# A change to a kernel

A Trainium2 kernel in raw Bass. Each change is traced through the code before it is run; then its result is given, and at the end why.

## The inputs

From the reference program:

~~~python
D_MODEL = 2048
BATCH = 1
SEQ = 256
DEPTH = 2
GRID_W = 64
D_MIX = D_MODEL
N_MIXERS = 4
D_GROUP = D_MIX // N_MIXERS
HEAD_DIM = 64
N_NA_HEADS = D_GROUP // HEAD_DIM
N_RET_HEADS = D_GROUP // HEAD_DIM
N_FFT_GROUPS = 4
FFT_GROUP_DIM = D_GROUP // N_FFT_GROUPS
NA_KH_MAX = 8
NA_KW = 16
RET_CHUNK = 128
CONV_WIDTH = 31
ROPE_BASE = 10000.0
EPS = 1e-6
N_IN_PIECES = 13
D_IN = N_IN_PIECES * D_GROUP
CTX_LEN = 256
N_MIXERS_2 = 2
N_POOL_LAYERS = (DEPTH + N_MIXERS_2 - 1) // N_MIXERS_2
N_MLA_LAYERS = DEPTH // N_MIXERS_2
POOL_WIDTH = D_MODEL
POOL_GROUPS = 4
POOL_GROUP_DIM = POOL_WIDTH // POOL_GROUPS
POOL_WINDOWS = (2, 4, 8, 16)
MLA_HEADS = 16
Q_LORA_RANK = 512
KV_LORA_RANK = 512
QK_NOPE_DIM = 128
QK_ROPE_DIM = 64
V_HEAD_DIM = 128
MLA_WIDTH = MLA_HEADS * V_HEAD_DIM
MLA_IN_WIDTH = Q_LORA_RANK + KV_LORA_RANK + QK_ROPE_DIM + MLA_WIDTH
MLA_SCALE = (QK_NOPE_DIM + QK_ROPE_DIM) ** -0.5
Q_BLOCK = 128
NORM_EPS = 1e-6
_drawn_inputs = setup_inputs
def setup_inputs(seed=0):
    out = dict(first_inputs(seed))
    for name, value in second_inputs(seed + 1).items():
        if name != "x":
            out[name + "_2"] = value
    return out
def setup_inputs(seed=0):
    import zlib
    import numpy as np
    out = dict(_drawn_inputs(seed))
    spreads = {}
    factors = {'norm_g': 8.0,
     'b_ada': 5.537,
     'na_rel_bias': 8.0,
     'conv_b': 8.0,
     'conv_ln_g': 8.0,
     'conv_ln_b': 8.0,
     'final_g': 29.602,
     'ada_b_2': 11.691,
     'pool_b_grp_2': 42.521,
     'mla_q_norm_2': 10.513,
     'post_norm_2': 3.232,
     'pool_scale_2': 4.172,
     'mla_kv_norm_2': 3.258}
    for name, (base, spread) in spreads.items():
        noise = np.random.default_rng([zlib.crc32(name.encode()), seed]).standard_normal(out[name].shape)
        drawn = base * np.exp(spread * noise) if base else spread * noise
        out[name] = __import__('jax').numpy.asarray(drawn.astype(out[name].dtype))
    for name, factor in factors.items():
        out[name] = (out[name] * factor).astype(out[name].dtype)
    return out
~~~

## The kernel

This version passes the check below. Parts that the changes do not touch are left out, as marked.

~~~python
from contextlib import ExitStack
import numpy as np
import concourse.bass as bass
from concourse import mybir
F32 = mybir.dt.float32
F32R = mybir.dt.float32r
ALU = mybir.AluOpType
ACT = mybir.ActivationFunctionType
AX_X = mybir.AxisListType.X
ds = bass.ds
P = 128
D = 2048
KT = D // P
SEQ = 256
TT = SEQ // P
DEPTH = 2
GRP = 512
NCH = GRP // P
HEADS = 8
HD = 64
GRID_W = 64
NA_KW = 16
TAB_R, TAB_C = 15, 31
TAPS = 31
HALO = TAPS // 2
PADDED = SEQ + 2 * HALO
EPS = 1e-6
MASKED = -1.0e30
RING = 4
SLOT_K = 2
BLK = KT // SLOT_K
ADA_W = 1024
ADA_SLOTS = KT
ADA_RING = 3
PIECES = [("na_q", 2, 1), ("na_k", 3, 1), ("na_v", 4, 0), ("ret_q", 6, 1), ("ret_k", 7, 1), ("ret_v", 8, 0),
          ("fft_x", 0, 0), ("cv_a", 10, 1), ("cv_b", 11, 1), ("na_g", 5, 1), ("cv_g", 12, 1), ("fft_g", 1, 1),
          ("ret_g", 9, 1)]
LINKS = 2 * 8 + 8 + 4 + 1
NAMES = [p[0] for p in PIECES]
NP_ = len(PIECES)
NFIN = 5
SMALL_STEP = 2 * NP_
OUT_STEP = SMALL_STEP + 1
STEPS = OUT_STEP + 2 * (D // GRP)
# ... lines 45 to 51 stand in the diff
for name_, n_ in [("c", 16), ("c2", 16), ("cctx", 16), ("norm_g", 32), ("pre", 32), ("b_ada", 192),
                  ("final_g", 16), ("post", 32), ("conv_b", 8), ("ln_g", 8), ("ln_b", 8), ("conv_w", 248),
                  ("b_grp", 16), ("p_scale", 16), ("q_norm", 4), ("kv_norm", 4), ("logit", 32)]:
    COLS[name_] = NCOL
    NCOL += n_
CUR = {}
CURW = 0
for name_, base_, per_, shift_, n_ in [("conv_w", "conv_w", 124, 0, 124), ("conv_b", "conv_b", 4, 0, 4),
                                       ("ln_g", "ln_g", 4, 0, 4), ("ln_b", "ln_b", 4, 0, 4),
                                       ("b_gate", "b_ada", 48, 32, 16), ("b_next", "b_ada", 48, 48, 32),
                                       ("norm_next", "norm_g", 16, 16, 16), ("lgam", None, 16, 0, 16),
                                       ("c_next", None, 16, 0, 16)]:
    CUR[name_] = (CURW, base_, per_, shift_, n_)
    CURW += n_
CTX = 256
ALL = SEQ + CTX
AT = ALL // P
POOL_WINDOWS = (2, 4, 8, 16)
MLA_HEADS = 16
PAIRS = MLA_HEADS // 2
NOPE, ROPE, VD = 128, 64, 128
LORA = 512
UQ_W = 2 * (NOPE + ROPE)
UKV_W = 2 * (NOPE + VD)
MLA_SCALE = float((NOPE + ROPE) ** -0.5)
POOL_STAGES = [s for g in range(4) for s in (("u", g, 8, 6), ("gate", g, 8, 8), ("grp", g, 2, 2))]
POOL_STAGES += [("out", q, 8, 8) for q in range(4)]
MLA_STAGES = [("ckv", 0, 8, 8), ("cq", 0, 8, 8), ("kr", 0, 2, 2), ("g", 0, 8, 8), ("g", 1, 8, 6), ("g", 2, 8, 0),
              ("g", 3, 8, 0)]
POOL0 = DEPTH * SLOTS_A
MLA0 = POOL0 + sum(s[2] for s in POOL_STAGES)
PAIR0 = MLA0 + sum(s[2] for s in MLA_STAGES)
MLA_OUT0 = PAIR0 + 4 * PAIRS
ADA_POOL0 = (4 + 6 * DEPTH) * ADA_SLOTS
ADA_MLA0 = ADA_POOL0 + 6 * ADA_SLOTS
# ... lines 87 to 113 left out
def pack(parts):
# ... lines 115 to 118 left out
    return at, np.ascontiguousarray(np.concatenate(list(parts.values()), 1).astype(np.float32))
# ... lines 120 to 145 left out
def program(nc, x, w_in, w_small, w_out, ada_w, cols_d, rel_d, tab_d, ctx_in, pool_in, pool_grp, pool_out, mla_in,
            mla_uq, mla_ukv, mla_out, pool_tab_d, rope_tab_d, x_save, out):
    TAB, _ = shape_tables()
    TABW = tab_d.shape[1]
    with ExitStack() as ctx:
# ... lines 151 to 157 left out
        ada_raw = sb("ada_raw", [P, ADA_RING, ADA_W])
# ... lines 159 to 174 left out
        nv = sb("nv", [P, TT * GRP], where=phase_a)
        rq = sb("rq", [P, NCH * SEQ], where=phase_a)
        rk = sb("rk", [P, NCH * SEQ], where=phase_a)
        rv = sb("rv", [P, TT * GRP], where=phase_a)
# ... lines 179 to 217 left out
        x2 = xs[:, :].rearrange("p (t n) -> p t n", t=TT)
# ... lines 219 to 265 left out
        ada_landed = [sem(f"ada_landed{r}") for r in range(ADA_RING)]
        ada_used = sem("ada_used")
        ada_cols = sem("ada_cols")
        ada_read = sem("ada_read")
# ... lines 270 to 283 left out
        ft_uv, ft_uv_sb, ft_y, ft_hi, ft_lo = (sem("ft_" + n) for n in ("uv", "uv_sb", "y", "hi", "lo"))
# ... lines 285 to 288 left out
        o_hi, o_lo = sem("o_hi"), sem("o_lo")
        x_back = sem("x_back")
        dg_ok, row_ps, row_ok = sem("dg_ok"), sem("row_ps"), sem("row_ok")
        mod_ok, rot, halo, na_sum, gated, dch_l = (sem(n) for n in ("mod_ok", "rot", "halo", "na_sum", "gated", "dch_l"))
        cur_ok = sem("cur_ok")
        res_ok, x_saved = sem("res_ok"), sem("x_saved")
        fin_n, fin_x, stored = sem("fin_n"), sem("fin_x"), sem("stored")
# ... lines 296 to 311 left out
        def layer_slots():
            for _, piece, _ in PIECES:
                for s in range(BLK):
                    yield "in", piece * GRP, s
# ... lines 316 to 318 left out
            for q in range(D // GRP):
                for s in OUT_ORDER:
                    yield "out", q * GRP, s
        @block.sync
        def _(sp):
# ... lines 324 to 329 left out
            with sp.Fori(0, DEPTH) as l:
                for g, (kind, at, s) in enumerate(layer_slots()):
                    if not (at == 0 and s == 0 and kind != "small"):
                        sp.wait_ge(w_lo, l * SLOTS_A + g + 1)
                    if kind == "in":
                        src = w_in_v[:, ds(l, 1), SLOT_K * s:SLOT_K * s + SLOT_K, at:at + GRP]
                    elif kind == "small":
                        src = small_v[:, ds(l, 1), NCH * at + SLOT_K * s:NCH * at + SLOT_K * s + SLOT_K, :]
                    else:
                        src = out_v[:, ds(l, 1), SLOT_K * s:SLOT_K * s + SLOT_K, at:at + GRP]
# ... lines 340 to 354 left out
            for kind, i, n, _ in POOL_STAGES:
                for s in range(n):
                    k = slice(SLOT_K * s, SLOT_K * s + SLOT_K)
                    at = i * GRP + (D if kind == "gate" else 0)
                    load(g, pgr[i, :, k, :] if kind == "grp" else (pout if kind == "out" else pin)[:, k, at:at + GRP])
                    g += 1
            for kind, i, n, _ in MLA_STAGES:
                for s in range(n):
                    k = slice(SLOT_K * s, SLOT_K * s + SLOT_K)
# ... lines 364 to 369 left out
                    else:
                        at = {"cq": 0, "ckv": LORA, "g": 2 * LORA + ROPE + i * GRP}[kind]
                        load(g, min_[:, k, at:at + GRP])
# ... lines 373 to 383 left out
            for q in range(4):
                for s in range(BLK):
                    load(g, mout[:, SLOT_K * s:SLOT_K * s + SLOT_K, q * GRP:(q + 1) * GRP])
                    g += 1
        @block.gpsimd
        def _(pool):
            pool.memset(ones[:, :], 1.0).then_inc(set_up, 1)
            pool.memset(ada_acc[:, :, :], 0.0).then_inc(w_lo, RING)
            pool.memset(small[:, :], 0.0).then_inc(w_used, RING)
            pool.memset(mod[:, :, :], 0.0).then_inc(ada_used, ADA_RING)
            pool.memset(csil[:, :, :], 0.0).then_inc(set_up, 1)
            pool.wait_ge(w_lo, RING)
            pool.wait_ge(w_used, RING)
            pool.wait_ge(ada_used, ADA_RING)
            pool.memset(ones[:, :], 1.0).then_inc(set_up, 1)
            pool.dma_start(x2, x.rearrange("(t p) n -> p t n", p=P)).then_inc(x_in, 16)
            pool.dma_start(x_save, x).then_inc(stored, 16)
            ada_v = ada_w.rearrange("l (k p) n -> p (l k) n", p=P)
            def ada_load(i, l, piece, k, count):
                pool.wait_ge(ada_used, count + 1)
                pool.dma_start(ada_raw[:, i % ADA_RING, :].unsqueeze(1),
                               ada_v[:, ds(l * KT + k, 1), piece * ADA_W:(piece + 1) * ADA_W]
                               ).then_inc(ada_landed[i % ADA_RING], 16)
            for i in range(4 * ADA_SLOTS):
                ada_load(i, 0, i // ADA_SLOTS, i % ADA_SLOTS, i)
            pool.wait_ge(stored, 16)
            for l in range(DEPTH):
                if l:
                    pool.wait_ge(cv_lo, l)
                for h in range(HEADS):
                    for par in range(2):
                        src = bass.AP(rel_d.tensor,
# ... lines 416 to 422 stand in the diff
                    ada_load(n, lay, piece, i % ADA_SLOTS, n)
                pool.wait_ge(o_lo, l * 8 + 8)
                pool.wait_ge(stored, 16 + 64 * l)
                pool.dma_start(x2, x_save.rearrange("(t p) n -> p t n", p=P)).then_inc(x_back, 16)
                for q in range(4):
                    pool.wait_ge(res_ok, l * 4 + q + 1)
                    pool.dma_start(x_save.rearrange("(t p) n -> p t n", p=P)[:, :, q * GRP:(q + 1) * GRP],
                                   x2[:, :, q * GRP:(q + 1) * GRP]).then_inc(stored, 16)
            pool.wait_ge(fin_x, 4)
            pool.wait_ge(stored, 16 + 64 * DEPTH)
            save_v, ctx_v = (a.rearrange("(t p) n -> p t n", p=P) for a in (x_save, ctx_in))
            pool.dma_start(save_v, x2).then_inc(stored, 16)
            pool.wait_ge(stored, 32 + 64 * DEPTH)
            pool.wait_ge(row_ok, 4 * DEPTH + 4)
            pool.dma_start(x4[:, 0:TT, :], save_v).then_inc(b_in, 16)
            pool.dma_start(x4[:, TT:AT, :], ctx_v).then_inc(b_in, 16)
            pool.dma_start(ptab[:, :], pool_tab_d).then_inc(b_in, 16)
            pool.dma_start(pid[:, :], rope_tab_d[:, 2 * SEQ + P:2 * SEQ + 2 * P]).then_inc(b_in, 16)
            for i in range(6 * ADA_SLOTS):
                j = i // ADA_SLOTS
                ada_load(ADA_POOL0 + i, *((2, 4 + j) if j < 2 else (3, j - 2)), i % ADA_SLOTS, ADA_POOL0 + i)
            pool.wait_ge(p_sc, 1)
            for q in range(4):
                if q:
                    pool.wait_ge(t_add, 4 * q)
                a = slice(q * GRP, (q + 1) * GRP)
                pool.dma_start(ub[:, 0:TT, :], save_v[:, :, a]).then_inc(t_x, 16)
                pool.dma_start(ub[:, TT:AT, :], ctx_v[:, :, a]).then_inc(t_x, 16)
            pool.wait_ge(t_add, 16)
            pool.dma_start(save_v, x4[:, 0:TT, :]).then_inc(t_save, 16)
            pool.dma_start(rtab[:, :], rope_tab_d).then_inc(t_save, 16)
            for i in range(2 * ADA_SLOTS):
                n = ADA_MLA0 + i
                ada_load(n, 3, 4 + i // ADA_SLOTS, i % ADA_SLOTS, n)
            pool.wait_ge(p_olo, 16)
            pool.dma_start(x4[:, 0:TT, :], save_v).then_inc(x_back, 16)
            pool.wait_ge(t_add, 16 + 8)
            pool.dma_start(out.rearrange("(t p) n -> p t n", p=P), x4[:, 0:TT, :]).then_inc(stored, 16)
            pool.wait_ge(stored, 48 + 64 * DEPTH)
        @block.tensor
        def _(pe):
# ... lines 464 to 467 left out
            def slot(g, count, turned, bank0, k0, first, last, act_h, act_l):
                r = g % RING
                pe.wait_ge(w_lo, count + RING + 1)
                for kk in range(SLOT_K):
                    a, z = first and kk == 0, last and kk == SLOT_K - 1
                    k = k0 + kk
                    if turned:
                        for j in range(NCH):
                            w = slice(kk * 512 + j * P, kk * 512 + (j + 1) * P)
                            mm = mm3(ps[:, bank0 + j // 2, (j % 2) * SEQ:(j % 2 + 1) * SEQ], wh[:, r, w], wl[:, r, w],
                                     act_h[:, k, :], act_l[:, k, :], a and j % 2 == 0, z)
                    else:
                        w = slice(kk * 512, (kk + 1) * 512)
                        for t in range(TT):
                            tk = slice(t * P, (t + 1) * P)
                            mm = mm3(ps[:, bank0 + t, :], act_h[:, k, tk], act_l[:, k, tk], wh[:, r, w], wl[:, r, w],
                                     a, z)
                mm.then_inc(w_used, 1)
            def ada_columns(n, bank_=7):
                pe.wait_ge(ada_used, (n + 1) * ADA_SLOTS + ADA_RING)
                if not (isinstance(n, int) and n == 0):
                    pe.wait_ge(ada_read, n)
                for v in range(2):
                    for j in range(8):
                        c = 256 + v * 8 + j
                        mm = pe.matmul(ps[:, bank_, c:c + 1], ada_acc[:, v, j * P:(j + 1) * P], ones[:, 0:1],
                                       start=True, stop=True)
                mm.then_inc(ada_cols, 1)
            pe.wait_ge(set_up, 3)
            pe.wait_ge(consts_in, 32)
            for n in range(4):
                ada_columns(n)
            with pe.Fori(0, DEPTH) as l:
                pe.wait_ge(xn_ok, l + 1)
                for n in range(8):
                    if n == 0:
                        pe.wait_ge(ada_read, l * 6 + 4)
                    for kk in range(2):
                        for t in range(TT):
                            k = 2 * n + kk
# ... lines 508 to 513 stand in the diff
                        pe.wait_ge(na_pt, l * HEADS + h + 1)
                        if h >= 2 and h % 2 == 0:
                            pe.wait_ge(na_out, l * 4 + h // 2)
                        lo = 64 * (h % 2)
                        for kt in range(TT):
                            mm = pe.matmul(ps[lo:lo + 64, 6, 0:SEQ], nv_[:, kt, h * HD:(h + 1) * HD],
                                           ptr[:, h % 2, kt * SEQ:(kt + 1) * SEQ], start=kt == 0, stop=kt == TT - 1)
                        mm.then_inc(na_pv, 1)
                    h = t - NA0 - 1
                    if 0 <= h < HEADS:
                        pe.wait_ge(na_probs, l * HEADS + h + 1)
                        if h:
                            pe.wait_ge(na_pt, l * HEADS + h)
                        for kt in range(TT):
                            for i in range(TT):
                                mm = pe.transpose(ps[:, 5, kt * SEQ + i * P:kt * SEQ + (i + 1) * P],
                                                  sp_[:, h % 2, i * SEQ + kt * P:i * SEQ + (kt + 1) * P], ident)
                        mm.then_inc(na_turned, 1)
                    h = t - NA0
                    if 0 <= h < HEADS:
                        if h == 0:
                            pe.wait_ge(piece_out, l * NP_ + 3)
                        else:
                            pe.wait_ge(na_biased, l * HEADS + h)
                        lo = 64 * (h % 2)
                        q_, k_ = chunks(nq), chunks(nk)
                        for i in range(TT):
                            mm = pe.matmul(ps[:, 4, i * SEQ:(i + 1) * SEQ],
                                           q_[lo:lo + 64, h // 2, i * P:(i + 1) * P],
                                           k_[lo:lo + 64, h // 2, :], start=True, stop=True)
                        mm.then_inc(na_scores, 1)
                    h = t - RET0 - 2
                    if 0 <= h < HEADS and h % 2:
                        pe.wait_ge(rt_sq, l * 4 + h // 2 + 1)
                        if h > 1:
                            pe.wait_ge(rt_var, l * 4 + h // 2)
                        pe.matmul(ps[:, 5, 0:SEQ], tb("head_mean"), sq_t, start=True, stop=True).then_inc(rt_ssq, 1)
                    h = t - RET0 - 1
                    if 0 <= h < HEADS:
                        pe.wait_ge(rt_p, l * HEADS + h + 1)
                        if h >= 2 and h % 2 == 0:
                            pe.wait_ge(rt_out, l * 4 + h // 2)
                        if h == 0:
                            pe.wait_ge(na_out, l * 4 + 4)
                        lo = 64 * (h % 2)
                        for kt in range(TT):
                            mm = pe.matmul(ps[lo:lo + 64, 6, 0:SEQ], rv_[:, kt, h * HD:(h + 1) * HD],
                                           rp[:, h % 2, kt * SEQ:(kt + 1) * SEQ], start=kt == 0, stop=kt == TT - 1)
                        mm.then_inc(rt_pv, 1)
                    h = t - RET0
                    if 0 <= h < HEADS:
                        if h == 0:
                            pe.wait_ge(piece_fin, l * NFIN + 2)
                            pe.wait_ge(piece_out, l * NP_ + 6)
                        else:
                            pe.wait_ge(rt_p, l * HEADS + h)
                        lo = 64 * (h % 2)
                        q_, k_ = chunks(rq), chunks(rk)
                        for j in range(TT):
                            mm = pe.matmul(ps[:, 4, j * SEQ:(j + 1) * SEQ],
# ... lines 574 to 592 stand in the diff
                                           start=kt == 0, stop=kt == TT - 1)
# ... lines 594 to 608 stand in the diff
                    if t == LN0 + 1:
                        pe.wait_ge(cv_sq, l + 1)
                        for c in range(NCH):
                            mm = pe.matmul(ps[:, 7, 0:SEQ], ones[:, :], chunks(gt)[:, c, :], start=c == 0,
                                           stop=c == NCH - 1)
                        mm.then_inc(cv_var, 1)
                for t in range(2 * NP_):
                    mixers(t)
                    p, turned = t // 2, PIECES[t // 2][2]
                    if t % 2 == 0:
                        if p == 0:
                            pe.wait_ge(ht_ok, l * 8 + 4)
                        if p >= 2:
                            pe.wait_ge(piece_out, l * NP_ + p - 1)
                    for i in range(RING):
                        g = t * RING + i
                        s = g % BLK
                        if p == 0:
                            pe.wait_ge(h_lo, l * 8 + s + 1)
                        slot(g, l * SLOTS_A + g, turned, 2 * (p % 2), SLOT_K * s, s == 0, s == BLK - 1, hh, hl)
                mixers(SMALL_STEP)
                pe.wait_ge(piece_out, l * NP_ + 12)
                for i in range(RING):
                    g = SMALL_STEP * RING + i
                    m, s = i // 2, i % 2
                    if i == 0:
                        pe.wait_ge(ft_lo, l * NCH + NCH)
                    if i == 2:
                        pe.wait_ge(cv_lo, l + 1)
                        pe.wait_ge(rt_var, l * 4 + 4)
                        pe.wait_ge(rt_p, l * 8 + 8)
                    slot(g, l * SLOTS_A + g, True, 2 + 2 * m, SLOT_K * s, s == 0, s == 1,
                         chunks(sh if m else yh), chunks(sl if m else yl))
                for q in range(4):
# ... lines 643 to 648 stand in the diff
                    elif q == 1:
                        pe.wait_ge(small_mul, l * 2 + 1)
                    else:
                        pe.wait_ge(res_ok, l * 4 + q - 1)
# ... lines 653 to 658 stand in the diff
            pe.wait_ge(fin_n, 1)
            for q in range(4):
                pe.wait_ge(dg_ok, 4 * DEPTH + q + 1)
                pe.wait_ge(row_ok, 4 * DEPTH + q)
                pe.matmul(ps[:, 7, :], ones[:, :], diag, start=True, stop=True).then_inc(row_ps, 1)
            def turn_x(n):
                pe.wait_ge(b_xn, n + 1)
                for k in range(KT):
                    if k >= 8:
                        pe.wait_ge(b_ht, n * KT + k - 7)
                    for t in range(AT):
                        mm = pe.transpose(ps[:, k % 8, t * P:(t + 1) * P], x4[:, t, k * P:(k + 1) * P],
                                          idm if n else pid[:, :])
                    mm.then_inc(b_T, 1)
            def slot_T(g, bank0, k0, first, last, ah, al, n, chunks_=NCH, per=1):
                r = g % RING
                pe.wait_ge(w_lo, g + RING + 1)
                for kk in range(SLOT_K):
                    a, z = first and kk == 0, last and kk == SLOT_K - 1
                    for j in range(chunks_):
                        w = slice(kk * 512 + j * P, kk * 512 + (j + 1) * P)
                        b, c = bank0 + j // per, (j % per) * n
                        mm = mm3(ps[:, b, c:c + n], wh[:, r, w], wl[:, r, w], ah[:, k0 + kk, 0:n], al[:, k0 + kk, 0:n],
                                 a and j % per == 0, z)
                mm.then_inc(w_used, 1)
            def slot_N(g, bank0, k0, first, last, ah, al, tiles_):
                r = g % RING
                pe.wait_ge(w_lo, g + RING + 1)
                for kk in range(SLOT_K):
                    w = slice(kk * 512, (kk + 1) * 512)
                    for t in range(tiles_):
                        tk = slice(t * P, (t + 1) * P)
# ... lines 691 to 695 left out
            for kind, i, n, _ in POOL_STAGES:
                if kind == "u" and i == 0:
                    pe.wait_ge(b_ht, KT - 4)
                elif kind == "u":
                    ada_columns(15 + i, 0)
                    pe.wait_ge(ada_read, 16 + i)
# ... lines 702 to 717 left out
                elif i == 0:
                    ada_columns(19, 0)
                    pe.wait_ge(ada_read, 20)
                elif i == 1:
                    pe.wait_ge(p_grp, 16)
                else:
                    pe.wait_ge(p_y, i - 1)
                    if i == 2:
                        ada_columns(20, 0)
                        pe.wait_ge(ada_read, 21)
# ... lines 728 to 744 left out
            ada_columns(21, 0)
# ... lines 746 to 755 left out
            for kind, i, n, _ in MLA_STAGES:
# ... lines 757 to 760 left out
                elif kind == "kr":
                    ada_columns(22)
                    pe.wait_ge(ada_read, 23)
# ... lines 764 to 777 left out
                elif i == 2:
                    pe.wait_ge(m_n, 3)
                    ada_columns(23)
# ... lines 781 to 783 left out
                for s in range(n):
# ... lines 785 to 788 left out
                    elif kind == "kr":
                        r = g % RING
                        pe.wait_ge(w_lo, g + RING + 1)
                        for kk in range(8):
                            w = slice(kk * P, (kk + 1) * P)
# ... lines 794 to 800 left out
            def proj_q(p, r0):
                for s in range(2):
                    r = (r0 + s) % RING
                    pe.wait_ge(w_lo, p * 4 + (PAIR0 + s + RING + 1))
                    for kk in range(SLOT_K):
                        a, z = s == 0 and kk == 0, s == 1 and kk == 1
                        k = 2 * s + kk
                        for j in range(3):
                            w = slice(kk * UQ_W + j * P, kk * UQ_W + (j + 1) * P)
# ... lines 810 to 813 left out
            def proj_kv(p, r0, s):
# ... lines 815 to 817 left out
                for kk in range(SLOT_K):
# ... lines 819 to 823 left out
                    for t in range(AT):
                        tk = slice(t * P, (t + 1) * P)
# ... lines 826 to 882 left out
            pe.wait_ge(ada_read, 24)
# ... lines 884 to 909 left out
        def _(act):
# ... lines 911 to 932 left out
            with act.Fori(0, DEPTH) as l:
                base = l * SLOTS_A
                act.wait_ge(ada_read, l * 6 + 4)
                for t in range(TT):
                    act.activation(bank(4 * t, 4), x2[:, t, :], ACT.Square,
# ... lines 938 to 940 left out
                act.wait_ge(stored, l * 64 + 16)
                act.activation(x2[:, 0, :], x2[:, 0, :], ACT.Copy, scale=small[:, 44:45])
                act.activation(x2[:, 1, :], x2[:, 1, :], ACT.Copy, scale=small[:, 45:46]).then_inc(xn_ok, 1)
# ... lines 944 to 983 left out
                def mixers(t):
# ... lines 985 to 1013 left out
                    g = (t - FFT0) // 2
                    if 0 <= g < NCH and (t - FFT0) % 2 == 0:
# ... lines 1016 to 1031 left out
                for t in range(STEPS):
                    his(t, base, l * STEPS)
                    if 2 <= t <= SMALL_STEP and t % 2 == 0:
                        pieces_out(t)
                    mixers(t)
# ... lines 1037 to 1045 left out
                    if t >= OUT_STEP and (t - OUT_STEP) % 2 == 0:
                        q = (t - OUT_STEP) // 2
                        act.wait_ge(row_ps, l * 4 + q + 1)
                        if q:
                            act.wait_ge(res_ok, l * 4 + q)
                        act.activation(row, ps[:, 7, :], ACT.Copy).then_inc(row_ok, 1)
                act.wait_ge(res_ok, l * 4 + 4)
            for t in range(TT):
                act.activation(bank(4 * t, 4), x2[:, t, :], ACT.Square,
# ... lines 1055 to 1057 left out
            act.wait_ge(stored, 64 * DEPTH + 16)
            act.activation(x2[:, 0, :], x2[:, 0, :], ACT.Copy, scale=small[:, 44:45])
            act.activation(x2[:, 1, :], x2[:, 1, :], ACT.Copy, scale=small[:, 45:46]).then_inc(fin_n, 1)
            for q in range(4):
# ... lines 1062 to 1064 left out
                act.activation(row, ps[:, 7, :], ACT.Copy).then_inc(row_ok, 1)
# ... lines 1066 to 1095 left out
            act.wait_ge(row_ok, 4 * DEPTH + 4)
            norm_tokens(0)
            def pool_extras(kind, i):
# ... lines 1099 to 1114 left out
                elif kind == "out":
                    q = i - 1
                    act.wait_ge(p_olo, 8)
                    y_out(q, bank4(4 * (q % 2), 4), x4[:, :, q * GRP:(q + 1) * GRP], 24, q, AT)
# ... lines 1119 to 1223 left out
            def mla_out_extras(q):
# ... lines 1225 to 1230 left out
                else:
                    y_out(4 + q - 1, bank4(4 + 2 * ((q - 1) % 2), 2), ym[:, :, (q - 1) * GRP:q * GRP], 40, q - 1, TT)
# ... lines 1233 to 1246 left out
        def _(dve):
# ... lines 1248 to 1262 left out
            def ada_result(n, kind, half, bias, norm, bank_=7):
# ... lines 1264 to 1267 left out
                ins.then_inc(ada_read, 1)
                if kind == 1:
                    dve.wait_ge(ada_read, n + 1)
# ... lines 1271 to 1286 left out
            for n in range(4):
# ... lines 1288 to 1290 left out
                for k in range(ADA_SLOTS):
                    i = n * ADA_SLOTS + k
                    if k:
                        dve.wait_ge(ada_used, i + ADA_RING)
                    ada_slot(i, i % ADA_RING, 16 * (i // ADA_RING + 1), k, 1, csil[:, 0, :])
            ada_result(3, 1, 1, cl("b_ada", 24, 8), cl("norm_g", 8, 8))
            def residual(l, q):
                dve.wait_ge(w_used, l * SLOTS_A + (OUT_STEP + 2 * q + 2) * RING + RING)
                dve.wait_ge(row_ok, l * 4 + q + 1)
                if q == 0:
                    dve.wait_ge(x_back, l * 16 + 16)
                y = bank(2 * (q % 2), 2).rearrange("p (t n) -> p t n", t=TT)
                g_ = gt[:, :].rearrange("p (t n) -> p t n", t=TT)
                if q:
                    dve.wait_ge(res_ok, l * 4 + q)
                dve.tensor_tensor(g_, y, bc(row, TT), ALU.mult).then_inc(gated, 1)
                dve.wait_ge(gated, l * 4 + q + 1)
                m = x2[:, :, q * GRP:(q + 1) * GRP]
                dve.tensor_tensor(m, m, g_, ALU.add).then_inc(res_ok, 1)
# ... lines 1310 to 1323 left out
            with dve.Fori(0, DEPTH) as l:
# ... lines 1325 to 1364 left out
                    elif name == "ret_k":
                        rotate(rk, 1)
                    elif name == "cv_b":
                        m = u[:, :, HALO:HALO + SEQ]
                        dve.tensor_tensor(m, m, chunks(gt), ALU.mult).then_inc(piece_fin, 1)
                    elif name == "na_g":
                        dve.wait_ge(na_out, l * 4 + 4)
                        m = o[:, 4:8, :]
                        dve.tensor_tensor(m, m, chunks(gt), ALU.mult).then_inc(piece_fin, 1)
                    elif name == "ret_g":
                        dve.wait_ge(rt_done, l * 4 + 4)
                        m = o[:, 8:12, :]
                        dve.tensor_tensor(m, m, chunks(gt), ALU.mult).then_inc(piece_fin, 1)
                    elif name == "cv_a":
                        dve.wait_ge(na_biased, l * HEADS + HEADS)
                        dve.memset(u[:, :, 0:HALO], 0.0)
                        dve.memset(u[:, :, HALO + SEQ:PADDED], 0.0).then_inc(halo, 1)
                def convolve(first, last):
                    for i in range(first, last):
                        tap, c = i // NCH, i % NCH
                        w_ = cu("conv_w", c * TAPS + tap)
                        if i == 0:
                            dve.wait_ge(halo, l + 1)
                            dve.wait_ge(piece_fin, l * NFIN + 3)
                        if tap == 0:
                            b_ = cu("conv_b", c)
                            ins = dve.tensor_scalar(yc[:, c, :], u[:, c, 0:SEQ], w_, b_, ALU.mult, ALU.add)
                        else:
                            dve.wait_ge(cv_tap, l * (TAPS * NCH) + i - NCH + 1)
                            ins = dve.scalar_tensor_tensor(yc[:, c, :], u[:, c, tap:tap + SEQ], w_, yc[:, c, :],
# ... lines 1395 to 1402 stand in the diff
                        else:
                            kind, half = (j - 2) // 2, j % 2
                            ada_result(n, kind, half,
                                       cu("b_next", 16 * kind + 8 * half, 8), cu("norm_next", 8 * half, 8))
                    h = t - NA0
                    if 0 <= h < HEADS:
                        if h == 0:
                            dve.wait_ge(slab_in, l * 256 + 256)
                        sl_ = slab_v[:, h, :, ::-1]
                        link_l(dve.tensor_tensor(bm[:, :].rearrange("p (e c) -> p e c", e=6), sl_,
                                                 bc(tb("mask"), 6), ALU.add))
                        dve.wait_ge(na_scores, l * HEADS + h + 1)
                        if h >= 2:
                            dve.wait_ge(na_turned, l * HEADS + h - 1)
                        for i in range(TT):
                            e = (2 - 2 * i) * GRID_W
                            dve.tensor_tensor(sp_[:, h % 2, i * SEQ:(i + 1) * SEQ], ps[:, 4, i * SEQ:(i + 1) * SEQ],
                                              bm[:, e:e + SEQ], ALU.add).then_inc(na_sum, 1)
                        dve.wait_ge(na_sum, l * 2 * HEADS + 2 * h + 2)
                        dve.tensor_reduce(small[:, 46:48], tiles(sp_[:, h % 2, :]), AX_X, ALU.max,
                                          negate=True).then_inc(na_biased, 1)
                    h = t - RET0
                    if 0 <= h < HEADS:
                        f_, b_ = cu("lgam", h), cu("lgam", HEADS + h)
                        link_l(dve.tensor_scalar(dec[:, :], tb("lag_f"), f_, None, ALU.mult))
                        dve.scalar_tensor_tensor(dec[:, :], tb("lag_b"), b_, dec[:, :], ALU.mult,
                                                 ALU.add).then_inc(rt_lag, 1)
                    h = t - RET0 - 1
                    if 0 <= h < HEADS and h % 2:
                        dve.wait_ge(rt_pv, l * HEADS + h + 1)
# ... lines 1433 to 1437 left out
                    if t == LN0:
                        dve.wait_ge(cv_mean, l + 1)
                        dve.scalar_tensor_tensor(yc, bc(ps[:, 7, 0:SEQ], NCH), -1.0 / GRP, yc, ALU.mult,
                                                 ALU.add).then_inc(cv_d, 1)
                    if t == LN0 + 1:
                        dve.wait_ge(cv_var, l + 1)
                        dve.tensor_scalar(ln_t, ps[:, 7, 0:SEQ], 1.0 / GRP, EPS, ALU.mult, ALU.add).then_inc(cv_v, 1)
                def mixers_last(t):
# ... lines 1446 to 1459 left out
                        dve.tensor_tensor(rp[:, h % 2, :], ps[:, 4, :], dec[:, :], ALU.mult).then_inc(rt_p, 1)
                    h = t - RET0 - 2
                    if 0 <= h < HEADS and h % 2:
                        dve.wait_ge(rt_std, l * 4 + h // 2 + 1)
                        link_l(dve.reciprocal(norm_t, norm_t))
                        m = o[:, 8 + h // 2, :]
                        dve.tensor_tensor(m, m, norm_t, ALU.mult).then_inc(rt_done, 1)
                    g = (t - FFT0) // 2
                    if 0 <= g < NCH and (t - FFT0) % 2:
                        dve.wait_ge(ft_hi, l * NCH + g + 1)
                        a = slice(g * SEQ, (g + 1) * SEQ)
                        dve.tensor_tensor(yl[:, a], ps[:, 7, 0:SEQ], yh[:, a].bitcast(F32),
                                          ALU.subtract).then_inc(ft_lo, 1)
                    if t == LN0 + 1:
                        dve.wait_ge(cv_std, l + 1)
                        link_l(dve.reciprocal(ln_t, ln_t))
                        dve.tensor_tensor(yc, yc, bc(ln_t, NCH), ALU.mult).then_inc(cv_n, 1)
                        dve.wait_ge(cv_hi, l + 1)
                        dve.tensor_tensor(sl[:, :], yc.rearrange("p c t -> p (c t)"), sh[:, :].bitcast(F32),
                                          ALU.subtract).then_inc(cv_lo, 1)
                def ada_in_layer(i):
                    j, k = i // ADA_SLOTS, i % ADA_SLOTS
                    n = 4 * ADA_SLOTS + i
                    if k:
                        dve.wait_ge(ada_used, l * (6 * ADA_SLOTS) + n + ADA_RING)
                    ada_slot(None, n % ADA_RING, l * (16 * 6 * ADA_SLOTS // ADA_RING) + 16 * (n // ADA_RING + 1), k,
                             1 if j < 2 else 2, csil[:, 0, :] if j < 2 else cu("c_next", 0, 16))
                linked = [0]
                def link_l(ins):
                    linked[0] += 1
# ... lines 1490 to 1506 stand in the diff
                        convolve((t - CONV0) * n, min((t - CONV0 + 1) * n, TAPS * NCH))
                        if t == LN0 - 1:
                            dve.wait_ge(cv_tap, l * (TAPS * NCH) + TAPS * NCH)
                            dve.tensor_copy(small[:, 52:53], small[:, 44:45]).then_inc(cv_y, 1)
                    if t == OUT_STEP:
                        for m in range(2):
                            dst = o[:, 12 * m:12 * m + 4, :]
                            dve.tensor_tensor(dst, bank(2 + 2 * m, 2).rearrange("p (c t) -> p c t", c=NCH), dst,
                                              ALU.mult).then_inc(small_mul, 1)
                    if t in (SMALL_STEP, OUT_STEP):
                        for i in range(4):
                            n = (t - SMALL_STEP) * 4 + i
                            k = SLOT_K * OUT_ORDER[n]
                            dve.wait_ge(o_hi, l * 8 + n + 1)
                            dve.tensor_tensor(hl[:, k:k + 2, :], o[:, k:k + 2, :], hh[:, k:k + 2, :].bitcast(F32),
                                              ALU.subtract).then_inc(o_lo, 1)
                    if t >= SMALL_STEP and t % 2 == 0 and t < STEPS:
                        q = (t - SMALL_STEP) // 2
                        if q:
                            dve.wait_ge(row_ps, l * 4 + q)
                        if q < 4:
                            diag_row(None, mod[:, 0, 32 + 4 * q:36 + 4 * q])
                    if t > OUT_STEP and (t - OUT_STEP) % 2 == 0:
                        residual(l, (t - OUT_STEP) // 2 - 1)
                residual(l, 3)
                assert linked[0] == LINKS, linked
            rstd_of_x(DEPTH)
            for q in range(4):
                if q:
# ... lines 1536 to 1539 left out
                dve.wait_ge(row_ok, 4 * DEPTH + q + 1)
                m = x2[:, :, q * GRP:(q + 1) * GRP]
# ... lines 1542 to 1547 left out
            def h_of(n):
# ... lines 1549 to 1554 left out
                for k in range(KT + 1):
                    if k < KT:
# ... lines 1557 to 1559 left out
                        for v in range(2):
                            a = slice(v * SEQ, (v + 1) * SEQ)
# ... lines 1562 to 1568 left out
            def ada_more(n, vecs):
                if n % ADA_SLOTS:
                    dve.wait_ge(ada_used, n + ADA_RING)
                ada_slot(n, n % ADA_RING, 16 * (n // ADA_RING + 1), n % ADA_SLOTS, vecs, csil[:, 1, :])
# ... lines 1573 to 1622 left out
            def y_norm(n, tiles_, t0):
# ... lines 1624 to 1629 left out
                dve.wait_ge(ada_read, 22 if n == 0 else 24)
                dve.tensor_tensor(m, m, bc(cl("post", 16 * n, 16), 2), ALU.mult).then_inc(t_gp, 1)
                dve.wait_ge(t_gp, n + 1)
            def tail(n, q, v_count, dg, ident_, row_, y, add, width, off):
# ... lines 1634 to 1644 left out
                c = slice(q * GRP, (q + 1) * GRP)
# ... lines 1646 to 1651 left out
                elif q == 0:
                    dve.wait_ge(x_back, 16 * DEPTH + 16)
# ... lines 1654 to 1780 left out
def kernel(**inputs):
# ... lines 1782 to 1792 left out
    assert cols.shape[1] == NCOL
# ... lines 1794 to 1816 left out
    args.append(nc.dram_tensor("x_save", (SEQ, D), F32, kind="Internal").ap())
# ... lines 1818 to 1821 left out
~~~

## The check

Each version is built for the chip and then run in the instruction-level simulator with its race detector on. The run must end, and the outputs must be finite and agree with the reference within bounds. A version can fail by a data race, a semaphore race, a deadlock, NaN or inf, wrong values, a read of memory that it has not written, or a refusal by the build. The simulator fills memory that was never written with NaN and refuses most reads of bytes that still belong to an earlier tile. The race detector takes semaphore waits and drains, with what follows from them, as order. Queue order serves between TensorE's matmuls and transposes, except in the row-tile case below; on another engine it does not order a compute instruction's write after an earlier compute instruction's read, whatever the distance. It also counts as data races, when nothing orders them, two engines on one PSUM bank and 32-partition quadrant, reads included; two matmuls from different row tiles of one tiling mode into one bank and quadrant; and two Pool instructions in which different Q7 cores both read or both write the same 16 partitions, the cores being counted from each operand's start partition. A wait on an engine's compute instruction covers its earlier compute instructions. Most reads of SBUF or PSUM bytes last written under another tensor's name are refused, padding included.

## Change 1, to the kernel above

~~~diff
--- before.py
+++ after.py
@@ -45,7 +45,10 @@
 SLOTS_A = STEPS * RING
 NA0, RET0, FFT0, CONV0, LN0 = 7, 16, 15, 18, 24
 CONV_STEPS = LN0 - CONV0
-ADA_STEPS = 24
+ADA_AT = [4] * 8 + [3, 3, 3, 3, 2, 2] + [3, 3, 2, 2, 2, 2, 2] + [2, 2, 2, 2, 2, 3, 3] + [3, 3, 3, 3, 2, 2] + [0]
+ADA_FIRST = [sum(ADA_AT[:t]) for t in range(len(ADA_AT))]
+ADA_END = [t for t in range(1, STEPS) if ADA_FIRST[t] % ADA_SLOTS == 0 and ADA_FIRST[t] > ADA_FIRST[t - 1]]
+assert len(ADA_AT) == STEPS and sum(ADA_AT) == 6 * ADA_SLOTS and len(ADA_END) == 6
 OUT_ORDER = [2, 3, 4, 5, 0, 1, 6, 7]
 COLS = {}
 NCOL = 0
@@ -416,7 +419,7 @@
                                       ((l * HEADS + h) * TAB_R + (5 - par)) * TAB_C + 15 - (GRID_W - 1),
                                       [[1, GRID_W], [TAB_C, 6], [1, GRID_W]])
                         pool.dma_start(slab_v[par * GRID_W:(par + 1) * GRID_W, h], src).then_inc(slab_in, 16)
-                for i in range(ADA_STEPS * 4):
+                for i in range(6 * ADA_SLOTS):
                     j = i // ADA_SLOTS
                     lay, piece = (l, 4 + j) if j < 2 else (l + 1, j - 2)
                     n = 4 * ADA_SLOTS + l * 6 * ADA_SLOTS + i
@@ -508,6 +511,7 @@
                             mm = pe.transpose(ps[:, n, kk * SEQ + t * P:kk * SEQ + (t + 1) * P],
                                               x2[:, t, k * P:(k + 1) * P], ident)
                     mm.then_inc(xT_ps, 1)
+                ada_made = [4]
                 def mixers(t):
                     h = t - NA0 - 2
                     if 0 <= h < HEADS:
@@ -574,19 +578,23 @@
                                            k_[lo:lo + 64, h // 2, j * P:(j + 1) * P],
                                            q_[lo:lo + 64, h // 2, :], start=True, stop=True)
                         mm.then_inc(rt_scores, 1)
-                    if t % 4 == 0 and 4 <= t <= ADA_STEPS:
+                    if t in ADA_END:
                         g = (t - FFT0) // 2
-                        if 0 <= g < NCH:
+                        if t >= OUT_STEP:
+                            pe.wait_ge(row_ok, l * 4 + (t - OUT_STEP) // 2 + 1)
+                        elif 0 <= g < NCH and (t - FFT0) % 2:
                             pe.wait_ge(ft_uv_sb, l * NCH + g + 1)
-                        elif g >= NCH:
-                            pe.wait_ge(ft_lo, l * NCH + NCH)
-                        ada_columns(l * 6 + t // 4 + 3)
+                        elif 0 < g <= NCH:
+                            pe.wait_ge(ft_lo, l * NCH + g)
+                        ada_columns(l * 6 + ADA_END.index(t) + 4)
+                        ada_made[0] = ADA_END.index(t) + 5
                     g = (t - FFT0) // 2
                     if 0 <= g < NCH and (t - FFT0) % 2 == 0:
                         if g == 0:
                             pe.wait_ge(piece_out, l * NP_ + 7)
                         else:
                             pe.wait_ge(ft_lo, l * NCH + g)
+                        pe.wait_ge(ada_read, l * 6 + ada_made[0])
                         dft = tb("dft_t").rearrange("p (k n) -> p k n", k=TT)
                         for kt in range(TT):
                             mm = pe.matmul(ps[:, 7, :], fx[:, kt, g * P:(g + 1) * P], dft[:, kt, :],
@@ -594,15 +602,14 @@
                         mm.then_inc(ft_uv, 1)
                     elif 0 <= g < NCH:
                         pe.wait_ge(ft_uv_sb, l * NCH + g + 1)
-                        if t % 4 == 0:
-                            pe.wait_ge(ada_read, l * 6 + t // 4 + 4)
+                        pe.wait_ge(ada_read, l * 6 + ada_made[0])
                         c = tb("dft_c")
                         pe.matmul(ps[:, 7, 0:SEQ], c[:, 0:P], uv[:, g % 2, 0:SEQ], start=True, stop=False)
                         pe.matmul(ps[:, 7, 0:SEQ], c[:, P:2 * P], uv[:, g % 2, SEQ:2 * SEQ], start=False,
                                   stop=True).then_inc(ft_y, 1)
                     if t == LN0:
                         pe.wait_ge(cv_y, l + 1)
-                        pe.wait_ge(ada_read, l * 6 + 10)
+                        pe.wait_ge(ada_read, l * 6 + ada_made[0])
                         for c in range(NCH):
                             mm = pe.matmul(ps[:, 7, 0:SEQ], ones[:, :], yc[:, c, :], start=c == 0, stop=c == NCH - 1)
                         mm.then_inc(cv_mean, 1)
@@ -643,6 +650,7 @@
                     pe.wait_ge(dg_ok, l * 4 + q + 1)
                     if q:
                         pe.wait_ge(row_ok, l * 4 + q)
+                    pe.wait_ge(ada_read, l * 6 + ada_made[0])
                     pe.matmul(ps[:, 7, :], ones[:, :], diag, start=True, stop=True).then_inc(row_ps, 1)
                     if q == 0:
                         pe.wait_ge(piece_out, l * NP_ + 13)
@@ -653,6 +661,8 @@
                     for i in range(BLK):
                         g = (OUT_STEP + 2 * q) * RING + i
                         s = OUT_ORDER[i]
+                        if i == RING and OUT_STEP + 2 * q + 1 in ADA_END:
+                            mixers(OUT_STEP + 2 * q + 1)
                         if q == 0:
                             pe.wait_ge(o_lo, l * 8 + i + 1)
                         slot(g, l * SLOTS_A + g, False, 2 * (q % 2), SLOT_K * s, i == 0, i == BLK - 1, hh, hl)
@@ -1395,8 +1405,8 @@
                                                            ALU.mult, ALU.add)
                         ins.then_inc(cv_tap, 1)
                 def mixers_first(t):
-                    if t % 4 == 0 and 4 <= t <= ADA_STEPS:
-                        j = t // 4 - 1
+                    if t in ADA_END:
+                        j = ADA_END.index(t)
                         n = l * 6 + (4 + j)
                         if j < 2:
                             ada_result(n, 2, j, cu("b_gate", 8 * j, 8), None)
@@ -1490,17 +1500,17 @@
                     ins.then_inc(dch_l, 1)
                     dve.wait_ge(dch_l, l * LINKS + linked[0])
                 for t in range(STEPS):
-                    ada_now = t < ADA_STEPS
+                    ada_now = list(range(ADA_FIRST[t], ADA_FIRST[t] + ADA_AT[t]))
                     for i in range(RING):
                         lo(t, i, base)
-                        if ada_now and t % 4:
-                            ada_in_layer(4 * t + i)
+                        if i < len(ada_now) and t not in ADA_END:
+                            ada_in_layer(ada_now[i])
                     if 2 <= t <= SMALL_STEP and t % 2 == 0:
                         pieces_fin(t)
                     mixers_first(t)
-                    if ada_now and t % 4 == 0:
-                        for i in range(RING):
-                            ada_in_layer(4 * t + i)
+                    if t in ADA_END:
+                        for i in ada_now:
+                            ada_in_layer(i)
                     mixers_last(t)
                     if CONV0 <= t < LN0:
                         n = -(-TAPS * NCH // CONV_STEPS)
~~~

### Trace

1. Hunks in order.
 - Constants: `ADA_AT`, `ADA_FIRST`, `ADA_END` replace `ADA_STEPS = 24`.
 - Pool: the load count becomes `6 * ADA_SLOTS` (`ada_raw`, `ada_used`, `ada_landed`).
 - PE: `ada_made = [4]` is added. `ada_columns` moves to the steps of `ADA_END`, with a new wait on `row_ok` and changed conditions for the waits on `ft_uv_sb` and `ft_lo` (bank 7).
 - PE: the FFT uv, FFT y, LN mean and diag matmuls wait on `ada_read` by `ada_made[0]` (bank 7).
 - PE: `mixers(OUT_STEP + 2 * q + 1)` is called in the middle of the output slots.
 - DVE: `ada_result` moves to `ADA_END`, and `ada_in_layer` runs the slots listed in `ada_now`.

2. Constants. `OUT_STEP` = 27 and `STEPS` = 35. `ADA_AT` has 8+6+7+7+6+1 = 35 entries, with sums 32+16+16+16+16+0 = 96. `ADA_FIRST` reaches 16 at t=4, 32 at 8, 48 at 14, 64 at 21, 80 at 28 and 96 at 34, so `ADA_END` = [4, 8, 14, 21, 28, 34]. The asserts hold. No entry exceeds 4, so `i < len(ada_now)` drops no slot.

3. Do the `ada_made` numbers fit? Index j makes n = 6l+4+j, and `ada_result` brings `ada_read` to n+1 = 6l+5+j. PE stores `index + 5`. The initial 4 equals what the previous layer or the prologue leaves. These agree.

4. PE at t=14: g = -1, so no FFT wait applies, and bank 7 has had only the ada columns since the turns of x. At t=15 the uv matmul waits for `ada_read` 6l+7. DVE reaches `mixers_first(14)` after `lo(14, i)` and `pieces_fin(14)`, which need PE work through step 13. No cycle appears there.

5. PE at t=21: g=3 with an even offset, so `pe.wait_ge(ft_lo, l * NCH + g)` asks for 3. DVE gives it in `mixers_last(20)`, itself behind `ft_hi` 3, so both readers of bank 7 are done. The columns are written, then uv for g=3 waits for `ada_read` 6l+8. DVE's `ada_result` at 21 needs only `ada_cols`, which has been issued by then. Bank 7 is ordered.

6. The old t=24 columns carried a wait for `ft_lo` at `l * NCH + NCH`, now gone from that step. Is the LN mean write at t=24 still ordered after the last FFT reads of bank 7? It waits for `cv_y`, which DVE increments at t=23, later in its program than the `ft_lo` subtract of `mixers_last(22)`. That subtract waited for ACT's `ft_hi`. A wait on an engine's compute instruction covers its earlier compute instructions, so `pe.wait_ge(cv_y, l + 1)` closes it.

7. PE at t=28: the call sits at q=0, i=4, after the four slots of step 27. `row_ok` >= 4l+1 means ACT has read bank 7. `ada_used` >= (6l+9)*16+3 needs in-layer slots 0..79, which DVE finishes at t=27. The next diag, q=1, waits for `ada_read` 6l+9, so it cannot overwrite columns that DVE still reads. At t=34 the wait is `row_ok` 4l+4. Next layer's turns and ACT's Square wait for `ada_read` 6(l+1)+4 = 6l+10, which is n = 6l+9 having been read. After the last layer, ACT's Square follows `res_ok`, a later DVE instruction. Bank 7 holds throughout.

8. `ada_acc`: is slot k=0 of a new sixteen written only after PE has read the old sum? At `ADA_END` steps `ada_in_layer` comes after `mixers_first`, whose result waits on the PE columns. At t=34 there are no slots, and t=0 of the next layer comes later still. The body of `ada_result` (lines 1264 to 1267) is left out; nothing here depends on more than its reading the columns PE announced.

9. Next, the Pool queue. Its order inside a layer is: all 96 `ada_load` calls, then `pool.wait_ge(o_lo, l * 8 + 8)`, `pool.wait_ge(stored, 16 + 64 * l)`, then `pool.dma_start(x2, x_save...).then_inc(x_back, 16)`. Each load starts with `pool.wait_ge(ada_used, count + 1)`. The semaphore starts at 3 (`ADA_RING`) and gains one per consumed slot, as PE's threshold `(n + 1) * ADA_SLOTS + ADA_RING` also implies. Load n can therefore issue once slots 0..n-3 are consumed.
 In the old schedule the last in-layer slot, i=95, was consumed at t=23, long before the output steps. Now it is consumed at t=33. Who needs `x_back`, and when?

10. `residual(l, 0)` contains `if q == 0: dve.wait_ge(x_back, l * 16 + 16)`. DVE calls residuals where `t > OUT_STEP and (t - OUT_STEP) % 2 == 0`, so `residual(l, 0)` falls at t=29.
 By then DVE has consumed in-layer slots through `ADA_FIRST[30] - 1` = 85, slots 83 to 85 having run in the `lo` loop of t=29.

11. With l=0: in-layer slot 85 is n = 64+85 = 149, so 150 slots are consumed and `ada_used` = 153. Load i=88 is n=152 and needs 153: it issues. Load i=89 is n=153 and needs 154: it waits. Slot i=86, which would give 154, is consumed by DVE at t=30.
 DVE is stopped in t=29 on `x_back` >= 16. The only `x_back` increment of this layer is the Pool DMA behind loads 89..95. Pool waits for DVE and DVE waits for Pool.

12. Can anything else break the cycle? `ada_used` is advanced by the DVE slots (the Pool memset gave only the first 3). The other `x_back` increment is in the late stage, after `p_olo`. The layer's DVE program is one in-order stream, so slot 86 cannot pass the wait. The residual's other waits are satisfiable: `w_used` through step 28 follows from PE slots whose `lo` parts DVE made at t=28, and `row_ok` 1 comes from t=27. PE then runs on and halts for later `w_lo` values, as does ACT for lack of DVE progress. No timing enters; the values alone decide it in layer 0.

13. Remaining places, briefly. `ada_landed` counts use n//3 as before, and 96/3 = 32 stays whole. `diag_row` reads `mod` columns from 32 up, made by j<2 at t=4 and 8, well before t=26. The code that fills the `cur` copies is left out, so its order against later slots cannot be judged; it would matter only at the next layer.

14. Weighing. The bank-7 moves, the dropped `ft_lo` wait and the accumulator reuse all close on printed lines. The Pool order does not: `x_back` is queued behind loads that need slots DVE consumes only after its own `x_back` wait. This is certain on every schedule and is met in the first layer at step 29, before any output exists. The forecast is a deadlock.

Verdict before the run: it deadlocks (chance of passing: 3 in 100).

### Result

The version deadlocked.

~~~text
DeadlockException: Deadlock detected!
simulate(): machine quiescent with 32 timeline(s) still parked — deadlock:
  core 0 I-12520: parked on SemWait { wait: SyncWait { sync_type: semaphore, id: 182, ant_name: Some("res_ok"), wait_mode: sem_ge_reg, wait_value: None, wait_reg: Some("Activation_tmp_12107") }, receive_overhead_ns: 8 }
  core 0 I-16006: parked on SemWait { wait: SyncWait { sync_type: semaphore, id: 171, ant_name: Some("x_back"), wait_mode: sem_ge_reg, wait_value: None, wait_reg: Some("DVE_tmp_16003") }, receive_overhead_ns: 7 }
  core 0 I-18060: parked on SemWait { wait: SyncWait { sync_type: semaphore, id: 105, ant_name: Some("w_lo"), wait_mode: sem_ge_reg, wait_value: None, wait_reg: Some("SP_tmp_1047") }, receive_overhead_ns: 0 }
  core 0 I-1929: parked on SemWait { wait: SyncWait { sync_type: semaphore, id: 110, ant_name: Some("ada_used"), wait_mode: sem_ge_imm, wait_value: Some(154), wait_reg: None }, receive_overhead_ns: 8 }
  core 0 I-5824: parked on SemWait { wait: SyncWait { sync_type: semaphore, id: 105, ant_name: Some("w_lo"), wait_mode: sem_ge_reg, wait_value: None, wait_reg: Some("PE_tmp_5821") }, receive_overhead_ns: 29 }
[cut]
~~~

## Trying a fix

Steps 9 to 12 found it: DVE is parked on `x_back`, and Pool on `ada_used` at 154, load i=89. The message is cut. The reload must precede loads that outlive `residual(l, 0)`; load 80 suits, because step 27's `o_lo` follows slot 79.

~~~diff
--- before.py
+++ after.py
@@ -421,11 +421,12 @@
                         pool.dma_start(slab_v[par * GRID_W:(par + 1) * GRID_W, h], src).then_inc(slab_in, 16)
                 for i in range(6 * ADA_SLOTS):
+                    if i == ADA_FIRST[OUT_STEP + 1]:
+                        pool.wait_ge(o_lo, l * 8 + 8)
+                        pool.wait_ge(stored, 16 + 64 * l)
+                        pool.dma_start(x2, x_save.rearrange("(t p) n -> p t n", p=P)).then_inc(x_back, 16)
                     j = i // ADA_SLOTS
                     lay, piece = (l, 4 + j) if j < 2 else (l + 1, j - 2)
                     n = 4 * ADA_SLOTS + l * 6 * ADA_SLOTS + i
                     ada_load(n, lay, piece, i % ADA_SLOTS, n)
-                pool.wait_ge(o_lo, l * 8 + 8)
-                pool.wait_ge(stored, 16 + 64 * l)
-                pool.dma_start(x2, x_save.rearrange("(t p) n -> p t n", p=P)).then_inc(x_back, 16)
                 for q in range(4):
                     pool.wait_ge(res_ok, l * 4 + q + 1)
~~~

Loads 0 to 79 cover every slot that DVE consumes through step 27, so `o_lo` reaches its count without load 80. The reload then needs no later slot, and `residual(l, 0)` can pass. Loads 80 to 95 follow the steps that consume them. The reload keeps both of its waits. The remaining risk is a fault in left-out lines, such as the refill of `cur`, now that slots run until step 33. Chance of passing: 88 in 100.

The patched version passed the check.

The run confirms that the reload before load 80 lets both layers finish in the simulator; the patched version was not run on a chip. The patch cures the fault and keeps the new slot schedule. Loads 80 to 82 now queue behind the `o_lo` wait; the saves stay behind load 95. The forecast's "Loads 80 to 95 follow the steps that consume them" is false: each is issued before its slot is consumed.

## Why change 1 failed

A queue in program order cannot issue a DMA that stands behind a wait which the DMA's own waiter satisfies only after it has waited for that DMA. Here the code's own semaphore waits decide it: load n needs slot n-3 consumed. Before the change slot 95 was consumed at t=23, so no load ahead of a layer's reload depended on that layer's residuals.

A chip would hang too, an unsatisfiable set of semaphore waits in the terms of the Trainium skill's page on debugging hangs.

The trace in hindsight. The forecast was right. Steps 9 to 11 decided it, and step 12 rightly excludes another source for either semaphore. The bank 7 checks (steps 4 to 7) rest on printed waits; the stop came in layer 0, so the failing run does not test the t=34 part. Step 8 leaned on the left-out body of `ada_result`, and step 13 left the `cur` copies open. The patched version keeps that schedule and passed the check, which settles both for the simulator only.

To carry over. When the consumption of a ring is moved later past another wait on the consumer, list what the producer's queue issues after the ring's loads. Compare the load at which it stalls with the slot the consumer reaches before it needs that later work.
